# A change to a kernel

A Trainium2 kernel in raw Bass. Each change is traced through the code before it is run; then its result is given, and at the end why.

## The inputs

From the reference program:

~~~python
D_MODEL = 1024
BATCH = 1
SEQ = 512
DEPTH = 2
ROPE_THETA = 10000.0
NORM_EPS = 1e-6
BRANCH_W = D_MODEL // 2
N_BRANCH = 3
GLA_HEADS = 4
GLA_DV = BRANCH_W // GLA_HEADS
GLA_DK = GLA_DV // 2
GLA_RANK = 16
GLA_TAU = 16.0
GLA_CHUNK = 64
GLA_QK_W = GLA_HEADS * GLA_DK
DIFF_HEADS = 4
DIFF_D = BRANCH_W // (2 * DIFF_HEADS)
DIFF_QK_W = DIFF_HEADS * 2 * DIFF_D
DIFF_QBLOCK = 128
DIL_HEADS = 8
DIL_HD = BRANCH_W // DIL_HEADS
DIL_W = DIL_HEADS * DIL_HD
DIL_PATTERNS = ((128, 1), (512, 4), (2048, 16))
DIL_QBLOCK = 64
IN_SPLITS = (
    GLA_QK_W, GLA_QK_W, BRANCH_W, BRANCH_W, GLA_RANK, GLA_RANK,
    DIFF_QK_W, DIFF_QK_W, BRANCH_W, BRANCH_W,
    DIL_W, DIL_W, BRANCH_W, BRANCH_W,
    N_BRANCH * D_MODEL,
)
IN_COLS = sum(IN_SPLITS)
kernel_name = "hybrid_gla_diff_dilated_encoder"
_drawn_inputs = setup_inputs
def setup_inputs(seed: int = 0) -> dict:
    key = jax.random.key(seed)
    ks = jax.random.split(key, 12)
    nrm = jax.random.normal
    return {
        "x": nrm(ks[0], (BATCH, SEQ, D_MODEL), jnp.float32),
        "norm_g": 1.0 + 0.02 * nrm(ks[1], (DEPTH, D_MODEL), jnp.float32),
        "w_in": nrm(ks[2], (DEPTH, D_MODEL, IN_COLS), jnp.float32) * D_MODEL ** -0.5,
        "gla_gate_up": nrm(ks[3], (DEPTH, 2, GLA_RANK, GLA_QK_W), jnp.float32) * GLA_RANK ** -0.5,
        "gla_gate_b": 0.02 * nrm(ks[4], (DEPTH, 2, GLA_QK_W), jnp.float32),
        "gla_norm_g": 1.0 + 0.02 * nrm(ks[5], (DEPTH, GLA_DV), jnp.float32),
        "diff_lambda": 0.1 * nrm(ks[6], (DEPTH, 4, DIFF_D), jnp.float32),
        "diff_norm_g": 1.0 + 0.02 * nrm(ks[7], (DEPTH, 2 * DIFF_D), jnp.float32),
        "w_branch": nrm(ks[8], (DEPTH, N_BRANCH, BRANCH_W, D_MODEL), jnp.float32) * BRANCH_W ** -0.5,
        "w_out": nrm(ks[9], (DEPTH, D_MODEL, D_MODEL), jnp.float32) * D_MODEL ** -0.5,
        "final_norm_g": 1.0 + 0.02 * nrm(ks[10], (D_MODEL,), jnp.float32),
    }
def setup_inputs(seed=0):
    import zlib
    import numpy as np
    out = dict(_drawn_inputs(seed))
    spreads = {}
    factors = {'gla_gate_b': 8.0, 'gla_norm_g': 6.054, 'diff_norm_g': 8.0, 'final_norm_g': 2.918}
    for name, (base, spread) in spreads.items():
        noise = np.random.default_rng([zlib.crc32(name.encode()), seed]).standard_normal(out[name].shape)
        drawn = base * np.exp(spread * noise) if base else spread * noise
        out[name] = __import__('jax').numpy.asarray(drawn.astype(out[name].dtype))
    for name, factor in factors.items():
        out[name] = (out[name] * factor).astype(out[name].dtype)
    return out
~~~

## The kernel

This version passes the check below. Parts that the changes do not touch are left out, as marked.

~~~python
import math
from contextlib import ExitStack
import numpy as np
import concourse.bass as bass
from concourse import mybir
F32 = mybir.dt.float32
F32R = mybir.dt.float32r
U32 = mybir.dt.uint32
ACT = mybir.ActivationFunctionType
ALU = mybir.AluOpType
AX_X = mybir.AxisListType.X
P = 128
DEPTH, S, D = 2, 512, 1024
KT = D // P
QB = S // P
NG = 4
# ... lines 17 to 20 left out
HD = 64
# ... lines 22 to 35 left out
assert sum(LOADS_LAYER) == ROWS_LAYER
SLOT = [1, 2, 0, 3, 0, 1, 2, 3, 0, 1, 2, 3, 0, 1, 2, 0, 3]
VALUES = ["bv", "cv", "av"]
assert len(SLOT) == GU and (GU - 3) % RAW == 2
SPLIT = 4
OUT_SLOT = [3, 1, 2, 0]
# ... lines 42 to 50 stand in the diff
C_GA, C_GD, C_LI, C_DL, NPAR = 0, 1, 2, 4, 260
class Signal:
    def __init__(self, sem, per, credit=0):
        self.sem, self.per, self.credit = sem, per, credit
    def at(self, n, k):
        return self.sem, n * self.per + (self.credit + k)
class Chain:
    def __init__(self, eng, steps, n):
        self.eng, self.steps, self.n, self.k = eng, steps, n, 0
    def did(self, ins):
        ins.then_inc(self.steps.sem, 1)
        self.k += 1
        return self.k
    def need(self, k):
        self.eng.wait_ge(*self.steps.at(self.n, k))
    def last(self):
        self.need(self.k)
# ... lines 68 to 82 left out
def q_of(n, head):
    return 6 * n + head
def high_of(n, head):
# ... lines 86 to 93 stand in the diff
    with ExitStack() as ctx:
        def sb(name, shape, dt=F32):
            return ctx.enter_context(nc.sbuf_tensor(name, shape, dt))
        def bank(name):
            return ctx.enter_context(nc.psum_tensor(name, [P, S], F32))
        def sig(name, per, credit=0):
            return Signal(ctx.enter_context(nc.semaphore(name)), per, credit)
        par = sb("par", [P, C_DL])
        up = sb("up", [P, P + 1])
        sc = sb("sc", [P, 8])
# ... lines 104 to 106 left out
        sums = sb("sums", [P, 16])
        rs = sb("rs", [P, 16])
# ... lines 109 to 114 left out
        ident = sb("ident", [P, P])
        mean = sb("mean", [P, P], F32R)
        big = sb("big", [P, KT, S])
        x, wt = big, big[:, 4:8, :]
        raw, rot = big[:, 0:2, :], big[:, 2:4, :]
        raw_b, rot_b = big[:, 4:6, :], big[:, 6:8, :]
        wt1 = big[:, 0:4, :]
# ... lines 122 to 127 left out
        with nc.sbuf_tensor("group", [P, 3 * NG, S], F32) as group:
# ... lines 129 to 131 left out
        sg = group[:, 3:6, :]
# ... lines 133 to 144 left out
        yh = sb("yh", [P, 3 * NG, S], F32R)
        six = sb("six", [P, 6, S])
        probs, sneg = six[:, 0:4, :], six[:, 4:6, :]
        gates = six[:, :, :].rearrange("p (n g) s -> p n g s", n=2)
        w = sb("w", [P, 2, S])
        za = w
        gstage = sb("gstage", [P, 2, S])
# ... lines 152 to 159 stand in the diff
        obank, mbank = bank("obank"), bank("mbank")
        zbanks = score + turn + [obank, mbank]
# ... lines 162 to 173 left out
        gate_done = sig("gate_done", 1)
        glaatt_done = sig("glaatt_done", 1)
# ... lines 176 to 182 stand in the diff
        xr_done = sig("xr_done", 1)
        rx_ready = sig("rx_ready", 1)
# ... lines 185 to 193 left out
        qk_high = sig("qk_high", 4)
        copied = [sig(f"copied{n}", 4 * 16) for n in range(2)]
# ... lines 196 to 203 stand in the diff
        act_grp = sig("act_grp", 4)
        dve_free = sig("dve_free", len(BY_DVE) * NG)
# ... lines 206 to 218 left out
        b_rotated = sig("b_rotated", 1)
        b_parts = sig("b_parts", 1)
# ... lines 221 to 233 stand in the diff
        mixed = sig("mixed", 8, 2)
        dve_mix = sig("dve_mix", 24)
# ... lines 236 to 243 left out
        c_parts = sig("c_parts", 1)
        pool_grp = sig("pool_grp", 3)
# ... lines 246 to 252 stand in the diff
        x_back = sig("x_back", 16)
        gloaded = [sig(f"gloaded{s}", 4 * 16) for s in range(2)]
        s_out = sig("s_out", 16)
        block = ctx.enter_context(nc.Block())
        def free_of(name, L, i):
            if name in BY_DVE:
                return dve_free.at(L, len(BY_DVE) * i + (BY_DVE.index(name) + 1))
# ... lines 260 to 268 left out
        def ul(k):
            return yh[:, KT + k, :] if k < 4 else yl[:, (3, 4, 5, 9)[k - 4], :]
        def gain_of(n, k):
            return gain[:, n * KT + k:n * KT + k + 1]
        def rows_of(head):
            return slice(HD * head, HD * head + HD)
        def low_parts(eng, t, n, head):
            own, other = rows_of(head), rows_of(1 - head)
            return eng.tensor_tensor(yh[other, q_of(n, head):low_of(n, head) + 1:4, :], t[own, 0:2, :],
# ... lines 278 to 299 stand in the diff
        def _(sp):
            for n in range(4):
                t = slice(2 * n, 2 * n + 2)
                sp.dma_start(x[:, t, :], x_d[:, t, :]).then_inc(s_x[n].sem, 16)
            def unit(L, row, slot):
                sp.dma_start(raw_w[:, slot, :, :], w_d[L * ROWS_LAYER + row, :, :].rearrange(
# ... lines 306 to 323 stand in the diff
                sp.wait_ge(*gstored[0].at(L * NG, 0))
                sp.dma_start(gstage[:, 0, 0:4 * HD], par_d[L, :, C_DL:NPAR]).then_inc(s_par.sem, 16)
                for n in range(RAW if L == 0 else 0, RAW + 1):
                    sp.wait_ge(*split_done.at(L, n + 1 - RAW))
                    unit(L, n, arrival(n)[0])
                if L:
                    sp.wait_ge(*x_ready.at(L, 0))
                    sp.dma_start(xkeep_d, x[:, :, :]).then_inc(x_kept.sem, 16)
                with sp.Fori(0, NG) as i:
                    sp.wait_ge(*soft_ready.at(L * NG + i, 0))
                    sp.dma_start(up[:, :], up_d[L * NG + i, :, :]).then_inc(s_up.sem, 16)
                    for j in range(GU):
# ... lines 336 to 346 stand in the diff
                    if row == BRANCH_ROW + 8:
                        sp.wait_ge(*tile_done.at(L, BRANCH_TILE + 1))
                        if L:
                            sp.wait_ge(*x_kept.at(0, 16))
                        sp.dma_start(x[:, :, :], xkeep_d if L else x_d).then_inc(x_back.sem, 16)
            for h, cols in enumerate(halves):
                for k, n in ((3, 2), (0, 2), (5, 2), (7, 1), (2, 1)):
                    if k >= 3:
                        sp.wait_ge(*out_ready.at(h, k + n - 3))
                    else:
                        sp.wait_ge(*out_pool.at(h, k + n))
                    sp.dma_start(out_d[:, k:k + n, cols], y[:, k:k + n, cols]).then_inc(s_out.sem, 16)
            sp.wait_ge(*s_out.at(0, 16 * 10))
        @block.gpsimd
        def _(pool):
            pool.sem_inc(split_done.sem, RAW)
            def split_high(L, i, n, slot, free):
# ... lines 364 to 368 left out
                pool.tensor_scalar(wh[:, slot, :, :], src, 1.0, 1.0, ALU.mult, ALU.mult).then_inc(pool_high.sem, 1)
            def split_low(L, i, n, slot):
# ... lines 371 to 373 left out
                for k in range(0, KT, KT // 2):
                    half = slice(k, k + KT // 2)
                    ins = pool.tensor_tensor(wl[:, slot, half, :], src[:, half, :], wh[:, slot, half, :].bitcast(F32), ALU.subtract)
# ... lines 377 to 380 left out
            for L in range(DEPTH):
# ... lines 382 to 384 left out
                pool.tensor_scalar(wh[:, OUT_SLOT[0], :, :], raw_w[:, arrival(0)[0], :, :], 1.0, 1.0, ALU.mult, ALU.mult).then_inc(pool_high.sem, 1)
# ... lines 386 to 399 left out
                def tiles(i):
                    G = L * NG + i
                    grp = Chain(pool, pool_grp, G)
                    for u in range(4, GU):
                        if u == 3 + UNIT_TILES.index("m1"):
# ... lines 405 to 410 left out
                            pool.tensor_tensor(raw[:, :, :], raw[:, :, :], rot[:, :, :], ALU.add).then_inc(c_rotated.sem, 1)
# ... lines 412 to 431 left out
                for c in range(12):
                    if c == BRANCH_SLOTS:
                        pool.wait_ge(*ab_normed.at((L + 1) * NG, 0))
                        apart(pool)
                        for k in range(2 * NG):
                            pool.tensor_scalar(yh[:, k, :], y[:, k, :], 1.0, 1.0, ALU.mult, ALU.mult).then_inc(yh_ab.sem, 1)
# ... lines 438 to 442 left out
            for h, cols in enumerate(halves):
                for k in range(3):
                    pool.wait_ge(*rx_ready.at(DEPTH + h, 1))
                    pool.wait_ge(*xg_done.at(0, k + 1))
                    apart(pool)
                    pool.tensor_tensor(y[:, k, cols], x[:, k, cols], rx[:, cols], ALU.mult).then_inc(out_pool.sem, 1)
# ... lines 449 to 455 stand in the diff
            act.dma_start(gain[:, :], gain_d).then_inc(s_gain.sem, 16)
            for n in range(RAW):
# ... lines 458 to 460 left out
            def high_unscaled(n, e):
                act.wait_ge(*x_ready.at(n - 1, e + 1))
                act.activation(uh(e), x[:, e, :], ACT.Copy, scale=gain_of(n, e)).then_inc(uh_ready.sem, 1)
# ... lines 464 to 468 left out
            def rsqrt_of_x(n):
                act.wait_ge(*(xsum_done.at(n - 1, 1) if n else xpart_done.at(0, KT)))
                act.activation(rx, mbank[:, :], ACT.Ln, bias=cst[:, 0:1], scale=P / D).then_inc(act_pre.sem, 1)
                act.wait_ge(*act_pre.at(n, 1))
                act.activation(mbank[:, :], rx, ACT.Exp, scale=-0.5).then_inc(xr_done.sem, 1)
                act.activation(rx, rx, ACT.Exp, scale=-0.5).then_inc(rx_ready.sem, 1)
# ... lines 475 to 483 left out
            for L in range(DEPTH):
                rsqrt_of_x(L)
                def high_scaled(*tiles):
                    for k in tiles:
                        act.wait_ge(*t_ready.at(L, k + 1))
                        act.activation(hh[:, k, :], tbanks[k % 3][:, :], ACT.Copy).then_inc(hh_ready.sem, 1)
# ... lines 490 to 495 left out
                def group(i, first):
# ... lines 497 to 559 left out
                    def high_parts(n):
                        act.wait_ge(*(b_rotated, c_rotated)[n].at(G, 1))
                        t = (w, raw)[n]
                        for head in range(2):
                            own = rows_of(head)
                            act.activation(yh[own, q_of(n, head):high_of(n, head) + 1:2, :], t[own, 0:2, :], ACT.Copy).then_inc(qk_high.sem, 1)
                    def copy_rows(n, tile, head, src):
                        other = rows_of(1 - src)
                        act.dma_start(yh[other, tile(n, head), :].bitcast(F32), yh[rows_of(src), tile(n, head), :].bitcast(F32)).then_inc(copied[n].sem, 16)
# ... lines 569 to 592 left out
                    act.activation(kend[:, :, :], turn[0][:, :].rearrange("p (b c) -> p b c", b=QB), ACT.Copy).then_inc(kend_ready.sem, 1)
                    swap_halves("ck")
                    copy_low(0)
                    def tanh_gate(k, name):
                        have(name)
                        act.activation(sg[:, k, :], proj[T[name] % 2][:, :], ACT.Tanh, scale=0.5).then_inc(tanh_done.sem, 1)
                    def merge_gate(m):
                        have(f"m{m}")
                        act.wait_ge(*gstored[m % 2].at(G, 16 * (m // 2)))
                        free(act.activation(gstage[:, m % 2, :], proj[T[f"m{m}"] % 2][:, :], ACT.Tanh, scale=0.5))
                        act.wait_ge(*free_of(f"m{m}", L, i))
                        act.dma_start(gate_d[i * 6 + m, :, :], gstage[:, m % 2, :]).then_inc(gstored[m % 2].sem, 16)
# ... lines 605 to 624 stand in the diff
                    exp(0)
                    exp(1)
# ... lines 627 to 672 stand in the diff
                with act.Fori(1, NG) as i:
                    group(i, False)
                act.wait_ge(*y_read.at((L + 1) * NG, 0))
                load_gates(0)
                load_gates(1)
                for k in range(2 * NG, 3 * NG):
                    act.activation(yh[:, k, :], y[:, k, :], ACT.Copy).then_inc(yh_c.sem, 1)
# ... lines 680 to 684 left out
                for e in range(KT if L + 1 < DEPTH else KT - 1):
# ... lines 686 to 688 left out
                    elif e < 3:
                        act.wait_ge(*xsq_done.at(DEPTH, e + 1))
                        act.activation(x[:, e, :], x[:, e, :], ACT.Copy, scale=gain_of(DEPTH, e)).then_inc(xg_done.sem, 1)
            act.wait_ge(*xacc_done.at(DEPTH, KT - 6))
            for h, cols in enumerate(halves):
# ... lines 694 to 696 left out
                act.activation(rcol[:, 2 * h:2 * h + 2], last_mean[h][:, 0:2], ACT.Sqrt, bias=cst[:, 0:1], scale=P / D).then_inc(std_done.sem, 1)
                act.wait_ge(*spread.at(h, 2))
                act.activation(rx[:, cols], last_r_copied[h][:, cols], ACT.Copy).then_inc(rx_ready.sem, 1)
        @block.vector
        def _(dve):
            dve.sem_inc(y_read.sem, 1)
            dve.sem_inc(z_read.sem, 6)
            dve.sem_inc(x_ready.sem, 8)
            dve.sem_inc(mixed.sem, 2)
# ... lines 706 to 714 left out
            def add_square(n, e):
# ... lines 716 to 718 left out
                dve.tensor_tensor(six[:, 0, :], six[:, 0, :], six[:, sq_slot(e), :], ALU.add).then_inc(xacc_done.sem, 1)
# ... lines 720 to 726 left out
            for L in range(DEPTH):
# ... lines 728 to 742 left out
                dve.tensor_tensor(turn[1][rows, :], turn[1][rows, :], rx[rows, :], ALU.mult).then_inc(low_scaled.sem, 1)
                dve.wait_ge(*low_scaled.at(L, 1))
                dve.tensor_copy(low[rows, :], turn[1][rows, :]).then_inc(low_rounded.sem, 1)
                dve.wait_ge(*low_rounded.at(L, 1))
                dve.tensor_tensor(low[more, :], turn[1][rows, :], low[rows, :].bitcast(F32), ALU.subtract).then_inc(low_ready.sem, 1)
# ... lines 748 to 757 left out
                def lambda_scales():
# ... lines 759 to 762 left out
                    chain.did(dve.tensor_scalar(sc[:, 3:4], par[:, C_GA:C_GA + 1], 0.5, None, ALU.mult))
                    chain.did(dve.tensor_scalar(sc[:, 4:5], par[:, C_GD:C_GD + 1], par[:, C_LI + 1:C_LI + 2], 0.5, ALU.mult, ALU.mult))
                    chain.last()
                    chain.close()
                    apart(dve)
                def group(i, first):
                    G = L * NG + i
# ... lines 770 to 776 stand in the diff
                        return ins.then_inc(dve_free.sem, 1)
                    dve.wait_ge(*gate_done.at(G, 1))
                    dve.tensor_scalar(rest, turn[0][:, :], up[:, P:P + 1], 0.0, ALU.add, ALU.min).then_inc(min_done.sem, 1)
                    dve.wait_ge(*soft_ready.at(G, 1))
                    grp.did(dve.tensor_tensor(rest, rest, qhat, ALU.subtract))
# ... lines 782 to 796 left out
                    for t, m in ((qhat, 0), (cum, 1), (rest, 1)):
                        ins = dve.tensor_tensor(t, raw[:, m, :], t, ALU.mult)
# ... lines 799 to 805 left out
                    dve.tensor_tensor(w[:, :, :], raw_b[:, :, :], rot_b[:, :, :], ALU.add).then_inc(b_rotated.sem, 1)
                    for head in range(2):
                        dve.wait_ge(*qk_high.at(G, head + 1))
# ... lines 809 to 822 left out
                    dve.tensor_tensor(attsum[:, :], att[:, 0, :], att[:, 1, :], ALU.add).then_inc(att_ready.sem, 1)
                    def row_max(j):
                        dve.wait_ge(*score_done.at(G, j + 1))
                        if j < 8:
                            dve.tensor_reduce(negmax[:, j:j + 1], score[j % 2][:, :], AX_X, ALU.max, negate=True).then_inc(max_ready.sem, 1)
                        else:
                            b = j % 4
# ... lines 830 to 836 stand in the diff
                    silu(1, "bg")
                    dve.wait_ge(*upd_done.at(G, 1))
                    f, b = slice(0, DK), slice(DK, P)
                    def update(n):
                        return (mbank if n % 2 else turn[1])[:, (n // 2) * DV:(n // 2 + 1) * DV]
                    for n in range(NC - 1):
# ... lines 843 to 845 left out
                        dve.scalar_tensor_tensor(state[f, n + 1, :], state[f, n, :], decay[f, n:n + 1], update(n)[f, :], ALU.mult, ALU.add)
                        ins = dve.scalar_tensor_tensor(state[b, r - 1, :], state[b, r, :], decay[b, r:r + 1], update(r)[b, :], ALU.mult, ALU.add)
# ... lines 848 to 872 stand in the diff
                            dve.wait_ge(*exp_done.at(G, c + 1))
                            grp.did(dve.reciprocal(rs[:, a:a + 2], sums[:, a:a + 2]))
                            grp.last()
                            dve.tensor_scalar(rs[:, c:c + 1], rs[:, c:c + 1], sc[:, 2:3], None, ALU.mult).then_inc(rs_ready.sem, 1)
                        else:
                            j = u + 4
                            dve.wait_ge(*exp_done.at(G, j + 1))
# ... lines 880 to 900 stand in the diff
                            dve.tensor_tensor(sq_low, mbank[:, :], sq_high.bitcast(F32), ALU.subtract).then_inc(sq_low_done.sem, 1)
# ... lines 902 to 940 stand in the diff
                with dve.Fori(1, NG) as i:
                    group(i, False)
                for k in range(3 * NG):
                    dve.wait_ge(*high_of_y(L, k))
                    dve.tensor_tensor(yl[:, k, :], y[:, k, :], yh[:, k, :].bitcast(F32), ALU.subtract).then_inc(yl_ready.sem, 1)
                mix = Chain(dve, dve_mix, L)
                for d in range(KT):
                    dve.wait_ge(*gloaded[d % 2].at(L, 16 * (d // 2 + 1)))
                    for g in range(3):
# ... lines 950 to 956 left out
                        dve.scalar_tensor_tensor(dst, gates[:, d % 2, g, :], 1.0, zbanks[zt % 6][:, :], ALU.add, ALU.mult).then_inc(z_read.sem, 1)
# ... lines 958 to 967 left out
                for e in range(KT if L + 1 < DEPTH else KT - 1):
                    dve.wait_ge(*tile_done.at(L, OUT_TILE + e + 1))
                    dve.scalar_tensor_tensor(x[:, e, :], proj[e % 2][:, :], 0.5, x[:, e, :], ALU.mult, ALU.add).then_inc(x_ready.sem, 1)
# ... lines 971 to 977 left out
            def last_update(h):
                dve.wait_ge(*tile_done.at(DEPTH - 1, OUT_TILE + KT + h))
                dve.scalar_tensor_tensor(x[:, KT - 1, halves[h]], last_out[h][:, halves[h]], 0.5, x[:, KT - 1, halves[h]],
                                         ALU.mult, ALU.add).then_inc(x_ready.sem, 1)
            def last_inverse(h):
                dve.wait_ge(*std_done.at(h, 1))
                dve.reciprocal(rcol[:, 2 * h:2 * h + 2], rcol[:, 2 * h:2 * h + 2]).then_inc(inv_done.sem, 1)
# ... lines 985 to 998 left out
        def _(pe):
# ... lines 1000 to 1018 left out
            for L in range(DEPTH):
# ... lines 1020 to 1026 left out
                def first_values():
                    def part(b, k, x_part, w_part, start, stop):
# ... lines 1029 to 1060 left out
                def group(i, first):
# ... lines 1062 to 1078 left out
                    def fill(steps):
                        nonlocal filled
                        while steps:
                            tile, k = divmod(filled, KT)
                            n = min(steps, KT - k)
                            project(FILLERS[tile], range(k, k + n))
                            filled, steps = filled + n, steps - n
# ... lines 1086 to 1131 left out
                    def scores(p):
                        if p == 0:
                            pe.wait_ge(*copied[0].at(G, 64))
                            pe.wait_ge(*att_ready.at(G, 1))
                        elif p < 5:
                            pe.wait_ge(*exp_done.at(G, 2 * p))
                        else:
                            pe.wait_ge(*max_ready.at(G, 2 * p))
                        if p == 4:
                            pe.wait_ge(*copied[1].at(G, 64))
# ... lines 1142 to 1159 stand in the diff
                                last = pe.matmul(dst, v[:, k, cols], weights[k], start=(k == 0), stop=(k == QB - 1))
                        last.then_inc(out_done.sem, 1)
                    def mean_of(dst, n):
                        pe.wait_ge(*sq_low_done.at(G, n))
                        pe.matmul(dst[:, :], mean[:, :], sq_high, start=True, stop=False)
                        pe.matmul(dst[:, :], mean[:, :], sq_low, start=False, stop=True).then_inc(out_done.sem, 1)
# ... lines 1166 to 1168 left out
                    fill(5)
                    pe.wait_ge(*state_ready.at(G, 1))
                    for b in range(QB):
                        t = slice(P * b, P * b + P)
                        pe.matmul(obank[:, t], v[:, b, 0:DV], attsum[:, t], start=(b == 0), stop=False, skip_group_check=True)
                        for n in (2 * b, 2 * b + 1):
# ... lines 1175 to 1212 stand in the diff
                with pe.Fori(0, 2) as half:
                    for c in range(6):
                        pe.wait_ge(*split_done.at(L, half * 6 + (BRANCH_ROW + c + 1)))
                        for is_low in range(2):
                            for zt in (2 * c, 2 * c + 1):
                                if not is_low:
                                    pe.wait_ge(*z_read.at(L, half * 12 + (zt - 5)))
# ... lines 1220 to 1277 left out
def tables():
    half = HD // 2
    inv = (1.0 / THETA ** (np.arange(0, HD, 2, dtype=np.float32) / HD)).astype(np.float32)
    ang = np.arange(S, dtype=np.float32)[:, None] * inv[None, :]
    lane = np.arange(P) % half
# ... lines 1283 to 1289 stand in the diff
    logs = np.where(count > 0, np.log(np.maximum(count, 1)), -1e30).astype(np.float32)
    t = np.arange(S) % CH
    cmask = np.ones((P, S), np.float32)
    cmask[:DK, t == 0] = 0
    cmask[DK:, t == CH - 1] = 0
    a, b = np.arange(P)[:, None], np.arange(P)[None, :]
# ... lines 1296 to 1305 left out
    at = columns()
# ... lines 1307 to 1324 left out
    for half in range(2):
# ... lines 1326 to 1350 left out
def kernel(x, norm_g, w_in, gla_gate_up, gla_gate_b, gla_norm_g, diff_lambda, diff_norm_g, w_branch, w_out, final_norm_g):
# ... lines 1352 to 1354 left out
        np.asarray(a) for a in (x, norm_g, w_in, gla_gate_up, gla_gate_b, gla_norm_g, diff_lambda, diff_norm_g, w_branch,
                                w_out, final_norm_g))
    cos, sin, lmask, cmask, gmask, ident = tables()
    arrays = {
        "x_t": np.ascontiguousarray(x.reshape(S, KT, P).transpose(2, 1, 0)),
        "weights": stream(w_in, w_branch, w_out),
        "params": parameters(gla_norm_g, diff_lambda, diff_norm_g),
        "decay_w": decay_projections(gla_gate_up, gla_gate_b),
# ... lines 1363 to 1374 stand in the diff
~~~

## The check

Each version is built for the chip and then run in the instruction-level simulator with its race detector on. The run must end, and the outputs must be finite and agree with the reference within bounds. A version can fail by a data race, a semaphore race, a deadlock, NaN or inf, wrong values, a read of memory that it has not written, or a refusal by the build. The simulator fills memory that was never written with NaN and refuses most reads of bytes that still belong to an earlier tile. The race detector takes semaphore waits and drains, with what follows from them, as order. Queue order serves between TensorE's matmuls and transposes, except in the row-tile case below; on another engine it does not order a compute instruction's write after an earlier compute instruction's read, whatever the distance. It also counts as data races, when nothing orders them, two engines on one PSUM bank and 32-partition quadrant, reads included; two matmuls from different row tiles of one tiling mode into one bank and quadrant; and two Pool instructions in which different Q7 cores both read or both write the same 16 partitions, the cores being counted from each operand's start partition. A wait on an engine's compute instruction covers its earlier compute instructions. Most reads of SBUF or PSUM bytes last written under another tensor's name are refused, padding included.

## Change 1, to the kernel above

~~~diff
--- before.py
+++ after.py
@@ -42,9 +42,10 @@
 BRANCH_SLOTS = 3
 LAYER_TILES = 1 + NG * NT + 24 + 8
 BRANCH_TILE, OUT_TILE = 1 + NG * NT, 1 + NG * NT + 24
-VIA = list(range(4,8))
-BY_PE = [u for u in range(12) if u not in VIA]
-PAIRS = len(VIA) // 2
+UNITS = 12
+PAIRS = UNITS // 2
+PAIR_BUFFERS = 3
+ROWS_AHEAD = 2 * P + 32
 FILLERS = ["cg", "m0", "m1", "m2", "m3", "m4", "m5"]
 BY_DVE = ["ag", "bg", "cg"]
 BY_ACT = [n for n in TILES if n not in BY_DVE]
@@ -86,8 +87,10 @@
     return 6 * n + 2 + head
 def low_of(n, head):
     return 6 * n + 4 + head
-def steps_of_weights():
-    return sum(2 if u in VIA else 3 for u in range(4)) + sum(1 for u in range(4, 12) if u not in VIA)
+def query_block(t, b):
+    return t.rearrange("p (m a n i) -> p m a n i", m=2, a=4, n=2)[:, b // 2, :, b % 2, :]
+def rows_past(b):
+    return 2 * P * (b // 2) + 32 * (b % 2)
 def unit_of(j):
     return j // 2 if j < 8 else j - 4
 def build(nc, x_d, w_d, par_d, up_d, gain_d, cos_d, sin_d, lmask_d, cmask_d, gmask_d, ident_d, out_d, gate_d, xkeep_d, turned_d):
@@ -152,8 +155,9 @@
         cos = sb("cos", [P, S])
         sin = sb("sin", [P, S])
         cmask = sb("cmask", [P, S])
-        lmask = sb("lmask", [P, 2 * S - P])
+        lmask = sb("lmask", [P, S + ROWS_AHEAD])
         gmask = sb("gmask", [P, 2, P], U32)
+        pair_spare = sb("pair_spare", [P, 2, S])
         proj = [bank("proj0"), bank("proj1")]
         score = [bank("score0"), bank("score1")]
         turn = [bank("turn0"), bank("turn1")]
@@ -176,7 +180,6 @@
         kturn_done = sig("kturn_done", 1)
         upd_done = sig("upd_done", 1)
         score_done = sig("score_done", 16)
-        turn_done = sig("turn_done", len(BY_PE))
         out_done = sig("out_done", 5)
         act_free = sig("act_free", len(BY_ACT) * NG, 2)
         xsq_done = sig("xsq_done", KT)
@@ -196,8 +199,7 @@
         tanh_done = sig("tanh_done", 3)
         kend_ready = sig("kend_ready", 1)
         exp_done = sig("exp_done", 16)
-        wt_ready = sig("wt_ready", len(BY_PE), 1)
-        scaled = sig("scaled", len(VIA))
+        scaled = sig("scaled", UNITS)
         sq_done = sig("sq_done", 2)
         sq_high_done = sig("sq_high_done", 2)
         r_done = sig("r_done", 1)
@@ -221,13 +223,12 @@
         att_ready = sig("att_ready", 1)
         state_ready = sig("state_ready", 1)
         max_ready = sig("max_ready", 16)
-        w_ready = sig("w_ready", len(BY_PE))
-        rs_ready = sig("rs_ready", len(VIA))
-        turned_32 = sig("turned_32", len(VIA))
+        rs_ready = sig("rs_ready", UNITS)
+        turned_32 = sig("turned_32", UNITS)
         y_read = sig("y_read", 3, 1)
         sq_low_done = sig("sq_low_done", 2)
         s_mean = sig("s_mean", 0)
-        dve_grp = sig("dve_grp", 15 + steps_of_weights())
+        dve_grp = sig("dve_grp", 23)
         ab_normed = sig("ab_normed", 1)
         yl_ready = sig("yl_ready", 3 * NG)
         z_read = sig("z_read", 24, 6)
@@ -246,7 +247,8 @@
         out_pool = sig("out_pool", 3)
         pool_high = sig("pool_high", ROWS_LAYER)
         sent = [sig(f"sent{m}", 16) for m in range(PAIRS)]
-        back = sig("back", PAIRS * 64)
+        back_b = sig("back_b", 2 * 64)
+        back_c = sig("back_c", 4 * 64)
         swapped = sig("swapped", 2 * 64)
         gstored = [sig(f"gstored{s}", 3 * 16, 16) for s in range(2)]
         x_kept = sig("x_kept", 16)
@@ -278,22 +280,14 @@
                                      yh[own, q_of(n, head):high_of(n, head) + 1:2, :].bitcast(F32), ALU.subtract)
         def by_quarter(t, n):
             return t.rearrange("p n s -> p (n s)").rearrange("p (c k n j) -> p k c n j", c=4, k=QB, n=2)[:, :, :, n, :]
-        def paired(t):
-            return t.rearrange("p k s -> p (k s)").rearrange("p (m k e) -> p m k e", m=2, k=QB)
+        def by_pair(t):
+            return t.rearrange("p k s -> p (k s)").rearrange("p (m a e) -> p m a e", m=2, a=4)
+        def keys_of(t, k):
+            return t.rearrange("p k s -> p (k s)").rearrange("p (a k e) -> p a k e", a=8, k=QB)[:, :, k, :]
+        def in_eighths(t):
+            return t.rearrange("p (a e) -> p a e", a=8)
         def pair_buffer(m):
-            return group[:, 8:10, :] if m == 1 else w
-        def by_token(t, b):
-            pair = t[:, 2 * P * (b // 2):2 * P * (b // 2) + 2 * P]
-            return pair.rearrange("p (a n j) -> p a n j", a=4, n=2)[:, :, b % 2, :]
-        def tokens(t, b):
-            return t[:, P * b:P * b + P].rearrange("p (a j) -> p a j", a=4)
-        def weights_used(G, u):
-            return turned_32.at(G, VIA.index(u) + 1) if u in VIA else w_ready.at(G, BY_PE.index(u) + 1)
-        def w_free(G, u):
-            if u in VIA:
-                m = VIA.index(u) // 2
-                return sent[m - 2].at(G, 16) if m >= 2 else turn_done.at(G, len([n for n in BY_PE if n < u]))
-            return turn_done.at(G, BY_PE.index(u - 2) + 1)
+            return (w, group[:, 8:10, :], pair_spare)[m % PAIR_BUFFERS]
         def apart(eng):
             eng.sem_inc(s_passed.sem, 1)
         @block.sync
@@ -306,18 +300,19 @@
                     "p (t c) -> p t c", c=P)).then_inc(loaded[slot].sem, 16)
             def send(G, m):
                 sp.wait_ge(*turned_32.at(G, 2 * m + 2))
-                sp.dma_start(turned_d[m, :, :, :].rearrange("x p j -> p x j"), pair_buffer(m)[:, :, :].rearrange("p n s -> p (n s)").rearrange(
-                    "p (x j) -> p x j", j=64)).then_inc(sent[m].sem, 16)
+                sp.dma_start(turned_d[m, :, :], pair_buffer(m)[:, :, :].rearrange("p n s -> p (n s)")).then_inc(sent[m].sem, 16)
             def bring(G, m):
-                u = VIA[2 * m]
-                if u == 4:
+                if m == 2:
                     sp.wait_ge(*c_parts.at(G, 1))
                     apart(sp)
+                if m == 4:
+                    sp.wait_ge(*out_done.at(G, 3))
+                    apart(sp)
                 sp.wait_ge(*sent[m].at(G, 16))
-                weights = paired(wt1 if u < 8 else wt)
+                weights = by_pair(wt1 if m in (2, 3) else wt)
                 for c in range(4):
-                    sp.dma_start(weights[32 * c:32 * c + 32, u % 4 // 2, :, :].rearrange("i k (a j) -> i (k a) j", j=64),
-                                 turned_d[m, QB * c:QB * c + QB, :, :].rearrange("x (a i) j -> i (x a) j", i=32)).then_inc(back.sem, 16)
+                    sp.dma_start(weights[32 * c:32 * c + 32, m % 2, :, :],
+                                 turned_d[m, :, :].rearrange("(a i) (c e) -> i c a e", a=4, c=4)[:, c, :, :]).then_inc((back_b if m < 2 else back_c).sem, 16)
             for L in range(DEPTH):
                 sp.wait_ge(*y_read.at(L * NG, 0))
                 sp.dma_start(par[:, :], par_d[L, :, 0:C_DL]).then_inc(s_par.sem, 16)
@@ -336,11 +331,20 @@
                         last = 4 + j - RAW if j >= RAW else 4 + max(n for n in range(GU) if n % RAW == j) - GU
                         sp.wait_ge(*split_done.at(L, i * GU + (last + 1)))
                         unit(L, i * GU + (4 + j), arrival(4 + j)[0])
+                        if j == 14:
+                            send(L * NG + i, 0)
                         if j == 15:
-                            send(L * NG + i, 0)
+                            bring(L * NG + i, 0)
                     send(L * NG + i, 1)
-                    bring(L * NG + i, 0)
                     bring(L * NG + i, 1)
+                    send(L * NG + i, 2)
+                    bring(L * NG + i, 2)
+                    send(L * NG + i, 3)
+                    bring(L * NG + i, 3)
+                    send(L * NG + i, 4)
+                    bring(L * NG + i, 4)
+                    send(L * NG + i, 5)
+                    bring(L * NG + i, 5)
                 for row in range(BRANCH_ROW + RAW, ROWS_LAYER):
                     sp.wait_ge(*split_done.at(L, row - RAW + 1))
                     unit(L, row, arrival(row)[0])
@@ -449,7 +453,6 @@
         @block.scalar
         def _(act):
             act.sem_inc(act_free.sem, 2)
-            act.sem_inc(wt_ready.sem, 1)
             act.sem_inc(soft_ready.sem, 1)
             for s in range(2):
                 act.sem_inc(gstored[s].sem, 16)
@@ -605,20 +608,13 @@
                     def exp(j):
                         act.wait_ge(*max_ready.at(G, j + 1))
                         if j >= 4:
-                            act.wait_ge(*weights_used(G, unit_of(j - 4)))
+                            act.wait_ge(*turned_32.at(G, unit_of(j - 4) + 1))
                         src, k = (score[j % 2][:, :], 1.0) if j < 8 else (sneg[:, j % 2, :], -1.0)
                         act.activation(probs[:, j % 4, :], src, ACT.Exp, bias=negmax[:, j:j + 1], scale=k,
                                        accum_out=sums[:, j:j + 1]).then_inc(exp_done.sem, 1)
-                    def turned(u):
-                        act.wait_ge(*turn_done.at(G, BY_PE.index(u) + 1))
-                        if u == 8:
-                            act.wait_ge(*out_done.at(G, 3))
-                        part = wt[:, :, u * P:u * P + P] if u < 4 else paired(wt)[:, u % 4 // 2, :, u % 2 * P:u % 2 * P + P]
-                        act.activation(part, turn[u % 2][:, :].rearrange("p (k q) -> p k q", k=QB),
-                                       ACT.Copy).then_inc(wt_ready.sem, 1)
                     def scale(u):
                         j = 2 * u if u < 4 else u + 4
-                        act.wait_ge(*rs_ready.at(G, VIA.index(u) + 1))
+                        act.wait_ge(*rs_ready.at(G, u + 1))
                         act.activation(probs[:, j % 4, :], probs[:, j % 4, :], ACT.Copy, scale=rs[:, j:j + 1]).then_inc(scaled.sem, 1)
                     tanh_gate(0, "ag")
                     tanh_gate(1, "bg")
@@ -627,46 +623,45 @@
                     for u in range(4):
                         exp(2 * u + 2)
                         exp(2 * u + 3)
+                        scale(u)
                         if u == 0:
                             high_parts(1)
                             act.wait_ge(*out_done.at(G, 1))
                             act.activation(mbank[:, :], obank[:, :], ACT.Square).then_inc(sq_done.sem, 1)
                             act.activation(sq_high, obank[:, :], ACT.Square).then_inc(sq_high_done.sem, 1)
-                        turned(u)
-                        if u == 0:
                             copy_high(1)
                             tanh_gate(2, "cg")
                         if u == 1:
                             copy_low(1)
                         if u >= 2:
                             merge_gate(u - 2)
+                    scale(4)
+                    exp(10)
+                    scale(5)
+                    exp(11)
+                    scale(6)
+                    exp(12)
+                    scale(7)
+                    exp(13)
                     act.wait_ge(*out_done.at(G, 3))
                     act.activation(sqb[:, :], obank[:, :], ACT.Square).then_inc(sq_done.sem, 1)
                     act.wait_ge(*out_done.at(G, 2))
                     act.activation(sq_high, obank[:, :], ACT.Square).then_inc(sq_high_done.sem, 1)
-                    scale(4)
-                    exp(10)
-                    scale(5)
-                    exp(11)
                     merge_gate(2)
-                    scale(6)
-                    exp(12)
-                    scale(7)
-                    exp(13)
+                    scale(8)
+                    exp(14)
+                    scale(9)
+                    exp(15)
+                    scale(10)
+                    scale(11)
+                    merge_gate(3)
                     act.wait_ge(*out_done.at(G, 2))
                     grp.did(act.activation(rr[:, 0, :], mbank[:, :], ACT.Ln, bias=cst[:, 0:1]))
                     act.wait_ge(*out_done.at(G, 4))
                     grp.did(act.activation(rr[:, 1, :], obank[:, :], ACT.Ln, bias=cst[:, 0:1]))
                     grp.last()
                     act.activation(rr[:, :, :], rr[:, :, :], ACT.Exp, scale=-0.5).then_inc(r_done.sem, 1)
-                    turned(8)
-                    turned(9)
-                    merge_gate(3)
-                    exp(14)
-                    exp(15)
-                    turned(10)
                     merge_gate(4)
-                    turned(11)
                     merge_gate(5)
                     grp.close()
                 group(0, True)
@@ -770,7 +765,6 @@
                     grp = Chain(dve, dve_grp, G)
                     dve.wait_ge(*up_rounded.at(G, 1))
                     dve.tensor_tensor(up_low[:, :], up[:, 0:P], up_high[:, :].bitcast(F32), ALU.subtract).then_inc(up_ready.sem, 1)
-                    dve.wait_ge(*wt_ready.at(G, 0))
                     def have(name):
                         dve.wait_ge(*tile_done.at(L, i * NT + (T[name] + 2)))
                     def free(ins):
@@ -830,7 +824,7 @@
                             if j >= 10:
                                 dve.wait_ge(*exp_done.at(G, j - 1))
                             apart(dve)
-                            dve.tensor_tensor_reduce(sneg[:, j % 2, :], score[j % 2][:, :], lmask[:, S - P - P * b:2 * S - P - P * b], -1.0, 3.0e38,
+                            dve.tensor_tensor_reduce(sneg[:, j % 2, :], score[j % 2][:, :], lmask[:, ROWS_AHEAD - rows_past(b):S + ROWS_AHEAD - rows_past(b)], -1.0, 3.0e38,
                                                      ALU.add, ALU.min, negmax[:, j:j + 1]).then_inc(max_ready.sem, 1)
                     row_max(0)
                     row_max(1)
@@ -848,25 +842,6 @@
                         if n < NC - 2:
                             grp.did(ins)
                     ins.then_inc(state_ready.sem, 1)
-                    def weights(u):
-                        if u < 4:
-                            if u >= 2:
-                                dve.wait_ge(*w_free(G, u))
-                            a, c = 2 * u, 2 * u + 1
-                            dve.wait_ge(*exp_done.at(G, c + 1))
-                            grp.did(dve.reciprocal(rs[:, a:a + 2], sums[:, a:a + 2]))
-                            grp.last()
-                            grp.did(dve.tensor_scalar(rs[:, c:c + 1], rs[:, c:c + 1], sc[:, 2:3], None, ALU.mult))
-                            grp.did(dve.tensor_scalar(w[:, u % 2, :], probs[:, a % 4, :], rs[:, a:a + 1], None, ALU.mult))
-                            grp.last()
-                            dve.scalar_tensor_tensor(w[:, u % 2, :], probs[:, c % 4, :], rs[:, c:c + 1], w[:, u % 2, :],
-                                                     ALU.mult, ALU.add).then_inc(w_ready.sem, 1)
-                        else:
-                            j = u + 4
-                            dve.wait_ge(*exp_done.at(G, j + 1))
-                            grp.did(dve.reciprocal(rs[:, j:j + 1], sums[:, j:j + 1]))
-                            grp.last()
-                            dve.tensor_scalar(probs[:, j % 4, :], probs[:, j % 4, :], rs[:, j:j + 1], None, ALU.mult).then_inc(w_ready.sem, 1)
                     def inverse(u):
                         if u < 4:
                             a, c = 2 * u, 2 * u + 1
@@ -880,21 +855,22 @@
                             dve.reciprocal(rs[:, j:j + 1], sums[:, j:j + 1]).then_inc(rs_ready.sem, 1)
                     def turn_32(u):
                         j = 2 * u if u < 4 else u + 4
-                        dve.wait_ge(*scaled.at(G, VIA.index(u) + 1))
+                        dve.wait_ge(*scaled.at(G, u + 1))
                         if u < 4:
-                            dve.wait_ge(*rs_ready.at(G, VIA.index(u) + 1))
+                            dve.wait_ge(*rs_ready.at(G, u + 1))
                             grp.did(dve.scalar_tensor_tensor(probs[:, j % 4, :], probs[:, (j + 1) % 4, :], rs[:, j + 1:j + 2], probs[:, j % 4, :],
                                                              ALU.mult, ALU.add))
                             grp.last()
-                        if u >= 2:
-                            dve.wait_ge(*w_free(G, u))
-                        dve.transpose(by_quarter(pair_buffer(VIA.index(u) // 2)[:, :, :], u % 2), probs[:, j % 4, :].rearrange("p (k c j) -> p k c j", k=QB, c=4)).then_inc(turned_32.sem, 1)
+                        if u % 2 == 0 and u // 2 >= PAIR_BUFFERS:
+                            dve.wait_ge(*sent[u // 2 - PAIR_BUFFERS].at(G, 16))
+                        dve.transpose(by_quarter(pair_buffer(u // 2)[:, :, :], u % 2), probs[:, j % 4, :].rearrange("p (k c j) -> p k c j", k=QB, c=4)).then_inc(turned_32.sem, 1)
                     dve.wait_ge(*b_parts.at(G, 1))
+                    inverse(0)
                     row_max(2)
                     row_max(3)
-                    weights(0)
+                    turn_32(0)
                     for u in range(1, 4):
-                        weights(u)
+                        inverse(u)
                         if u == 1:
                             dve.wait_ge(*sq_done.at(G, 1))
                             dve.wait_ge(*sq_high_done.at(G, 1))
@@ -902,39 +878,33 @@
                             dve.scalar_tensor_tensor(y[:, i, :], obank[:, :], sc[:, 3:4], sg[:, 0, :], ALU.mult, ALU.mult).then_inc(y_read.sem, 1)
                         row_max(2 * u + 2)
                         row_max(2 * u + 3)
+                        turn_32(u)
                         if u == 1:
                             silu(2, "cg")
-                    inverse(4)
-                    row_max(10)
-                    turn_32(4)
+                    for u in range(4, 8):
+                        inverse(u)
+                        row_max(u + 6)
+                        turn_32(u)
                     dve.wait_ge(*sq_done.at(G, 2))
                     dve.wait_ge(*sq_high_done.at(G, 2))
                     dve.tensor_tensor(sq_low, sqb[:, :], sq_high.bitcast(F32), ALU.subtract).then_inc(sq_low_done.sem, 1)
                     dve.scalar_tensor_tensor(y[:, NG + i, :], obank[:, :], sc[:, 4:5], sg[:, 1, :], ALU.mult, ALU.mult).then_inc(y_read.sem, 1)
-                    inverse(5)
-                    row_max(11)
-                    turn_32(5)
-                    inverse(6)
-                    row_max(12)
-                    row_max(13)
-                    turn_32(6)
-                    inverse(7)
-                    turn_32(7)
-                    weights(8)
+                    inverse(8)
                     row_max(14)
-                    weights(9)
+                    turn_32(8)
+                    inverse(9)
                     row_max(15)
+                    turn_32(9)
+                    inverse(10)
+                    turn_32(10)
+                    inverse(11)
+                    turn_32(11)
                     dve.wait_ge(*r_done.at(G, 1))
                     dve.wait_ge(*y_read.at(G, 2))
                     grp.did(dve.tensor_tensor(y[:, i, :], y[:, i, :], rr[:, 0, :], ALU.mult))
                     dve.tensor_tensor(y[:, NG + i, :], y[:, NG + i, :], rr[:, 1, :], ALU.mult).then_inc(ab_normed.sem, 1)
-                    weights(10)
-                    weights(11)
                     dve.wait_ge(*out_done.at(G, 5))
-                    h0, h1 = rows_of(0), rows_of(1)
-                    for b in range(QB):
-                        dve.scalar_tensor_tensor(tokens(y[h0, 2 * NG + i, :], b), by_token(mbank[h0, :], b), 0.5, tokens(sg[h0, 2, :], b), ALU.mult, ALU.mult)
-                    dve.scalar_tensor_tensor(y[h1, 2 * NG + i, :], mbank[h1, :], 0.5, sg[h1, 2, :], ALU.mult, ALU.mult).then_inc(y_read.sem, 1)
+                    dve.scalar_tensor_tensor(y[:, 2 * NG + i, :], mbank[:, :], 0.5, sg[:, 2, :], ALU.mult, ALU.mult).then_inc(y_read.sem, 1)
                     dve.wait_ge(*y_read.at(G, 3))
                     grp.close()
                 group(0, True)
@@ -1142,18 +1112,9 @@
                         n = p // 4
                         for half in range(2):
                             head, b = (half, p) if n == 0 else ((p - 4) // 2, 2 * (p % 2) + half)
-                            q = slice(P * b, P * b + P)
-                            pe.matmul(score[half][:, :], yh[:, q_of(n, head), q], yh[:, high_of(n, head), :], start=True, stop=False)
-                            pe.matmul(score[half][:, :], yh[:, q_of(n, head), q], yh[:, low_of(n, head), :], start=False, stop=True).then_inc(score_done.sem, 1)
-                    def turn_weights(u):
-                        turned = BY_PE.index(u)
-                        pe.wait_ge(*w_ready.at(G, turned + 1))
-                        if turned >= 2:
-                            pe.wait_ge(*wt_ready.at(G, turned - 1))
-                        for k in range(QB):
-                            part = w[:, u % 2, P * k:P * k + P] if u < 4 else probs[:, u % 4, P * k:P * k + P]
-                            last = pe.transpose(turn[u % 2][:, P * k:P * k + P], part, ident[:, :])
-                        last.then_inc(turn_done.sem, 1)
+                            queries = query_block(yh[:, q_of(n, head), :], b)
+                            pe.matmul(score[half][:, :], queries, yh[:, high_of(n, head), :], start=True, stop=False)
+                            pe.matmul(score[half][:, :], queries, yh[:, low_of(n, head), :], start=False, stop=True).then_inc(score_done.sem, 1)
                     def values(*products):
                         for k in range(QB):
                             for dst, cols, weights in products:
@@ -1175,38 +1136,28 @@
                             t = slice(CH * n, CH * n + CH)
                             last = pe.matmul(obank[:, t], state[:, n, :], qhat[:, t], start=False, stop=(n == NC - 1), skip_group_check=True)
                     last.then_inc(out_done.sem, 1)
-                    turn_weights(0)
                     for u in range(1, 4):
                         scores(u + 1)
                         fill(5)
                         if u == 1:
                             mean_of(mbank, 1)
-                        turn_weights(u)
-                    fill(3)
-                    pe.wait_ge(*wt_ready.at(G, 4))
-                    values((obank[:, :], slice(P, 2 * P), [wt[:, k, :] for k in range(QB)]))
                     scores(5)
+                    fill(5)
+                    scores(6)
+                    fill(5)
+                    pe.wait_ge(*y_read.at(G, 1))
+                    pe.wait_ge(*back_b.at(G, 2 * 64))
+                    values((in_eighths(obank[:, :]), slice(P, 2 * P), [keys_of(wt, k) for k in range(QB)]))
+                    scores(7)
                     fill(6)
                     pe.wait_ge(*y_read.at(G, 2))
                     mean_of(obank, 2)
-                    scores(6)
-                    fill(4)
-                    scores(7)
-                    fill(3)
-                    turn_weights(8)
-                    fill(2)
-                    turn_weights(9)
-                    fill(8)
-                    turn_weights(10)
-                    fill(2)
-                    turn_weights(11)
-                    fill(4)
+                    fill(16)
                     assert filled == KT * len(FILLERS)
                     pe.wait_ge(*r_done.at(G, 1))
-                    pe.wait_ge(*back.at(G, PAIRS * 64))
-                    pe.wait_ge(*wt_ready.at(G, len(BY_PE)))
-                    values((mbank[0:HD, :].rearrange("p (m e) -> p m e", m=2), slice(2 * P, 2 * P + HD), [paired(wt1)[:, :, k, :] for k in range(QB)]),
-                           (mbank[HD:P, :].rearrange("p (m e) -> p m e", m=2), slice(2 * P + HD, 3 * P), [paired(wt)[:, :, k, :] for k in range(QB)]))
+                    pe.wait_ge(*back_c.at(G, 4 * 64))
+                    values((in_eighths(mbank[0:HD, :]), slice(2 * P, 2 * P + HD), [keys_of(wt1, k) for k in range(QB)]),
+                           (in_eighths(mbank[HD:P, :]), slice(2 * P + HD, 3 * P), [keys_of(wt, k) for k in range(QB)]))
                 group(0, True)
                 with pe.Fori(1, NG) as i:
                     group(i, False)
@@ -1283,7 +1234,8 @@
     sign = np.where(np.arange(P) % HD < half, -1.0, 1.0).astype(np.float32)
     cos = np.cos(ang)[:, lane].T
     sin = np.sin(ang)[:, lane].T * sign[:, None]
-    ahead = np.arange(P)[:, None] + (S - P) - np.arange(2 * S - P)[None, :]
+    row = 64 * (np.arange(P) // 32) + np.arange(P) % 32
+    ahead = row[:, None] + ROWS_AHEAD - np.arange(S + ROWS_AHEAD)[None, :]
     count = np.zeros(ahead.shape, np.int64)
     for window, dil in PATTERNS:
         count += (ahead % dil == 0) & (np.abs(ahead) // dil <= window // (2 * dil))
@@ -1363,12 +1315,12 @@
         "gains": np.ascontiguousarray(np.concatenate([norm_g, final_norm_g[None]]).reshape((DEPTH + 1) * KT, P).T),
         "cos_t": cos, "sin_t": sin, "lmask_t": lmask, "cmask_t": cmask, "gmask_t": gmask, "ident_t": ident,
     }
-    nc = bacc.Bacc("TRN2", target_bir_lowering=False, num_devices=1, dynamic_dma_scratch_size=8192)
+    nc = bacc.Bacc("TRN2", target_bir_lowering=False, num_devices=1, dynamic_dma_scratch_size=4096)
     args = [nc.dram_tensor(n, a.shape, mybir.dt.from_np(a.dtype), kind="ExternalInput").ap() for n, a in arrays.items()]
     out = nc.dram_tensor("out_t", (P, KT, S), F32, kind="ExternalOutput").ap()
     gate_scratch = nc.dram_tensor("gate_scratch", (3 * KT, P, S), F32, kind="Internal").ap()
     x_scratch = nc.dram_tensor("x_scratch", (P, KT, S), F32, kind="Internal").ap()
-    turn_scratch = nc.dram_tensor("turn_scratch", (PAIRS, 16, P, 64), F32, kind="Internal").ap()
+    turn_scratch = nc.dram_tensor("turn_scratch", (PAIRS, P, 2 * S), F32, kind="Internal").ap()
     build(nc, *args, out, gate_scratch, x_scratch, turn_scratch)
     r = run(nc, [arrays], core_ids=[0])
     return np.ascontiguousarray(r.results[0]["out_t"].transpose(2, 1, 0)).reshape(1, S, D)
~~~

### Trace

1. Hunks in order.
 - Constants: `VIA`/`BY_PE` go; `UNITS = 12`, `PAIRS = 6`, `PAIR_BUFFERS = 3`, `ROWS_AHEAD = 288`.
 - Helpers: `query_block`, `rows_past` replace `steps_of_weights`.
 - SBUF: `lmask` is 800 columns wide, `pair_spare` [P,2,512] is new. DMA scratch falls from 8192 to 4096.
 - Semaphores: `turn_done`, `wt_ready`, `w_ready` go; `scaled`, `rs_ready`, `turned_32` count 12; `dve_grp` counts 23; `back` splits into `back_b` (128) and `back_c` (256).
 - Views: `by_pair`, `keys_of`, `in_eighths`, `pair_buffer(m)` = w, group[8:10], pair_spare in rotation.
 - SP: `send`/`bring` for six pairs, the first inside the unit loop.
 - ACT: `turned` goes, `scale` serves all units, and the tail is reordered.
 - DVE: `weights` goes, `inverse`/`turn_32` serve all units; the last product is one instruction.
 - PE: `turn_weights` goes, queries are permuted, the `values` operands change.
 - Tables and DRAM: `ahead` is rebuilt; `turn_scratch` is (6,128,1024).

2. Space. `pair_spare` adds 2·512·4 = 4096 bytes per partition. `lmask` loses 96·4 = 384. The scratch gives back 4096. Net −384, and no printed DMA is issued from Pool. Closed.

3. Query order and mask. `query_block` gives row 32a+i of block b the query 256(b//2)+64a+32(b%2)+i. The table has `row = 64 * (p // 32) + p % 32`. The slice starts at 288 − rows_past(b), so ahead = row + rows_past − s, the true distance. For b=3, rows_past = 288 and the slice is 0:512; for b=0 it is 288:800. Both fit. The stationary operand is [128, 4, 32], 128 columns with partitions from dim 0; element steps along a partition are what the Trainium skill's SBUF page allows. The builder's own check of a 3-D stationary is not printed.

4. Do the weights return in natural order? DVE transposes 32×32 blocks, so buffer[32a+j, 256c+64k+32n+i] = probs[32a+i, 128k+32c+j]. `send` copies rows as they are. `bring` with `"(a i) (c e) -> i c a e"` puts at partition 32c+j, pair m%2, block a, column 64k+32n+i the weight for key 128k+32c+j and query 256(m%2)+64a+32n+i. `keys_of` reads position 256A+64k+e with A = 4(m%2)+a, which is query 64A+e. Partition 32c+j with chunk k matches `v[:, k, cols]`. The output through `in_eighths` is natural, so dropping `by_token` is right. Units 4–7 are head 0 (`wt1`), units 8–11 head 1 (`wt`), as `values` expects.

5. Counts. Old `dve_grp`: 15 + 12 + 4 = 31. New: for u<4 one `did` in `inverse` and one in `turn_32`, 8 in all; u≥4 has none. 15+8 = 23. `back_b`: 2 pairs·4 DMAs·16 = 128; `back_c`: 256. PE fills: printed 5+15+5+5+6+16 = 52, the old printed ones 5+15+3+6+4+3+2+8+2+4 = 52. The assertion is unchanged.

6. Probability slots. Does `exp(4)` overwrite slot 0 too soon? It waits `turned_32` for unit 0. `exp(10)` reuses slot 2 of j=6 and waits for unit 3; `exp(15)` waits for unit 7. `scale(u)` waits `rs_ready`, which follows `exp_done`. In `turn_32` the in-place sum is followed by `grp.last()` before the transpose. No hole.

7. Cross-engine order, first units. DVE: `inverse(0)` needs exp_done 2; row_max(2),(3) need scores(1); `turn_32(0)` needs `scaled` 1, issued by ACT after exp(3), which needs row_max(3), already earlier on DVE. u=1: row_max(4),(5) precede `turn_32(1)`, and ACT runs exp(4), exp(5), scale(1). Same shape to u=3. Middle: `scale(6)`, `exp(12)`: rs_ready 7 from `inverse(6)` (exp_done 11), max_ready 13 from row_max(12) after scores(6). `turn_32(6)` also waits `sent[0]`. ACT waits `out_done` 3 only after exp(13), and none of its inputs need scores(7). Tail: row_max(14) follows scores(7), which follows `values`; scale(8) needs `inverse(8)`, exp_done 13. No cycle among the three.

8. Does SP close a cycle, now that PE waits `back_b` mid-group? `send(0)` follows unit j=14, `bring(0)` j=15, `send(1)` j=16. The assertion leaves RAW among 3, 4, 6, 12; the 4+j loads after an initial RAW+1 units give RAW=3. Then j=14 waits for the split of unit 15, j=16 for that of unit 17. Unit n takes `SLOT[n - 1]`: unit 15 takes `SLOT[14] = 2`, last held by index 10, and unit 17 takes `SLOT[16] = 3`, last held by index 11. `3 + UNIT_TILES.index("cg")` with fourteen tiles in filler order would make these cg and m0. Four fill steps lie in left-out lines, so filled is 24 after u=3 (m1 complete) and 34 after scores(6) and its fill (m2 complete at 32). Thus both splits can finish before PE reaches `back_b`. Steps 32–33 start m3 and need `merge_gate(1)`, which ACT issues at u=3. If Pool split unit 18's high part before unit 17's low, m2 would be needed, which is complete at step 32, so this would not lock; those Pool lines are left out.

9. Buffer reuse. w: units 0,1, then 6,7 after `sent[0]`. group[8:10]: units 2,3, then 8,9 after `sent[1]`. pair_spare: units 4,5, then 10,11 after `sent[2]`. The early write of w is after `b_parts`, as `weights(0)` was. The early write of group[8:10] at `turn_32(2)` follows the DVE wait on `sq_done` 1, thus `out_done` 1, when the linear-attention matmuls have finished; the rest of that region's names are left out.

10. `wt`. It aliases raw_b/rot_b; `bring(0)` waits `sent[0]`, hence `turned_32` 2, after DVE summed raw_b and rot_b. Pairs 4,5 overwrite it after `out_done` 3, when PE has read pairs 0,1. `wt1` keeps the `c_parts` wait. Into the next group: PE waits `back_c`, DVE waits `out_done` 5, so all sends and brings of pairs have landed; that also covers `turned_d` reuse and the dropped `wt_ready.at(G, 0)` wait.

11. PSUM. obank: `values` waits y_read 1; `mean_of(obank, 2)` waits y_read 2 and sq_low_done 2. mbank: the last `values` waits `r_done`. Score banks: scores(5..7) wait max_ready 10, 12, 14, after DVE has read. The `out_done` order stays 1 to 5.

12. Weighing. Layout, counts, slots and reuse all close. The riskiest new access is `bring(0)`/`bring(1)` into `wt` with PE waiting `back_b` mid-group; the fills before it, at step 24 after u=3, leave no cycle on the printed lines. The residue is unseen Pool ordering and unseen aliases. The forecast is a pass.

Verdict before the run: it passes the check (chance of passing: 73 in 100).

### Result

The version was refused by the build.

~~~text
AssertionError: matmul: the stationary operand (lhsT) lowers to [[6144, 128], [64, 4], [1, 32]], which must be a [K, M] pattern with exactly one free dimension (got 3 dims including the partition dim); slice or rearrange lhsT so its free dims merge (the compiler back end: "RHS AP can only have one free dimension")
  line 968, in build: @block.tensor
  line 1161, in _: group(0, True)
  line 1127, in group: scores(0)
  line 1116, in scores: pe.matmul(score[half][:, :], queries, yh[:, high_of(n, head), :], start=True, stop=False)
~~~

## Trying a fix

The build stops in `scores(0)`, at the first `pe.matmul` of `queries`. Its stationary operand lowers to `[[6144, 128], [64, 4], [1, 32]]`: 6144 = 12 * 512 is a row of `yh`, and `query_block` picks four runs of 32 columns, 64 apart. The gap forbids merging, while lhsT may have one free dimension. The change set this off by replacing the plain slice `P * b:P * b + P`. This repair takes a one-dimensional query block, a matching mask and weights that still reach the products in natural query order. Restoring the slice moves block parity n outside a: query = 256m + 128n + 32a + i. So here the transposed buffer becomes (c n k i), and the returned weights (m n a k i). Step-2 queries would also have one free dimension, but need strided transpose output; contiguous blocks keep both simple.

~~~diff
--- before.py
+++ after.py
@@ -46,5 +46,5 @@
 PAIRS = UNITS // 2
 PAIR_BUFFERS = 3
-ROWS_AHEAD = 2 * P + 32
+ROWS_AHEAD = S - P
 FILLERS = ["cg", "m0", "m1", "m2", "m3", "m4", "m5"]
 BY_DVE = ["ag", "bg", "cg"]
@@ -88,8 +88,6 @@
 def low_of(n, head):
     return 6 * n + 4 + head
-def query_block(t, b):
-    return t.rearrange("p (m a n i) -> p m a n i", m=2, a=4, n=2)[:, b // 2, :, b % 2, :]
 def rows_past(b):
-    return 2 * P * (b // 2) + 32 * (b % 2)
+    return P * b
 def unit_of(j):
     return j // 2 if j < 8 else j - 4
@@ -248,6 +246,6 @@
         pool_high = sig("pool_high", ROWS_LAYER)
         sent = [sig(f"sent{m}", 16) for m in range(PAIRS)]
-        back_b = sig("back_b", 2 * 64)
-        back_c = sig("back_c", 4 * 64)
+        back_b = sig("back_b", 2 * 128)
+        back_c = sig("back_c", 4 * 128)
         swapped = sig("swapped", 2 * 64)
         gstored = [sig(f"gstored{s}", 3 * 16, 16) for s in range(2)]
@@ -280,11 +278,11 @@
                                      yh[own, q_of(n, head):high_of(n, head) + 1:2, :].bitcast(F32), ALU.subtract)
         def by_quarter(t, n):
-            return t.rearrange("p n s -> p (n s)").rearrange("p (c k n j) -> p k c n j", c=4, k=QB, n=2)[:, :, :, n, :]
+            return t.rearrange("p n s -> p (n s)").rearrange("p (c n k j) -> p k c n j", c=4, n=2, k=QB)[:, :, :, n, :]
         def by_pair(t):
-            return t.rearrange("p k s -> p (k s)").rearrange("p (m a e) -> p m a e", m=2, a=4)
+            return t.rearrange("p k s -> p (k s)").rearrange("p (m n a e) -> p m n a e", m=2, n=2, a=4)
         def keys_of(t, k):
-            return t.rearrange("p k s -> p (k s)").rearrange("p (a k e) -> p a k e", a=8, k=QB)[:, :, k, :]
-        def in_eighths(t):
-            return t.rearrange("p (a e) -> p a e", a=8)
+            return t.rearrange("p k s -> p (k s)").rearrange("p (a k e) -> p a k e", a=16, k=QB)[:, :, k, :]
+        def in_sixteenths(t):
+            return t.rearrange("p (a e) -> p a e", a=16)
         def pair_buffer(m):
             return (w, group[:, 8:10, :], pair_spare)[m % PAIR_BUFFERS]
@@ -312,6 +310,7 @@
                 weights = by_pair(wt1 if m in (2, 3) else wt)
                 for c in range(4):
-                    sp.dma_start(weights[32 * c:32 * c + 32, m % 2, :, :],
-                                 turned_d[m, :, :].rearrange("(a i) (c e) -> i c a e", a=4, c=4)[:, c, :, :]).then_inc((back_b if m < 2 else back_c).sem, 16)
+                    for n in range(2):
+                        sp.dma_start(weights[32 * c:32 * c + 32, m % 2, n, :, :],
+                                     turned_d[m, :, :].rearrange("(a i) (c n e) -> i c n a e", a=4, c=4, n=2)[:, c, n, :, :]).then_inc((back_b if m < 2 else back_c).sem, 16)
             for L in range(DEPTH):
                 sp.wait_ge(*y_read.at(L * NG, 0))
@@ -1113,5 +1112,5 @@
                         for half in range(2):
                             head, b = (half, p) if n == 0 else ((p - 4) // 2, 2 * (p % 2) + half)
-                            queries = query_block(yh[:, q_of(n, head), :], b)
+                            queries = yh[:, q_of(n, head), P * b:P * b + P]
                             pe.matmul(score[half][:, :], queries, yh[:, high_of(n, head), :], start=True, stop=False)
                             pe.matmul(score[half][:, :], queries, yh[:, low_of(n, head), :], start=False, stop=True).then_inc(score_done.sem, 1)
@@ -1147,6 +1146,6 @@
                     fill(5)
                     pe.wait_ge(*y_read.at(G, 1))
-                    pe.wait_ge(*back_b.at(G, 2 * 64))
-                    values((in_eighths(obank[:, :]), slice(P, 2 * P), [keys_of(wt, k) for k in range(QB)]))
+                    pe.wait_ge(*back_b.at(G, 2 * 128))
+                    values((in_sixteenths(obank[:, :]), slice(P, 2 * P), [keys_of(wt, k) for k in range(QB)]))
                     scores(7)
                     fill(6)
@@ -1156,7 +1155,7 @@
                     assert filled == KT * len(FILLERS)
                     pe.wait_ge(*r_done.at(G, 1))
-                    pe.wait_ge(*back_c.at(G, 4 * 64))
-                    values((in_eighths(mbank[0:HD, :]), slice(2 * P, 2 * P + HD), [keys_of(wt1, k) for k in range(QB)]),
-                           (in_eighths(mbank[HD:P, :]), slice(2 * P + HD, 3 * P), [keys_of(wt, k) for k in range(QB)]))
+                    pe.wait_ge(*back_c.at(G, 4 * 128))
+                    values((in_sixteenths(mbank[0:HD, :]), slice(2 * P, 2 * P + HD), [keys_of(wt1, k) for k in range(QB)]),
+                           (in_sixteenths(mbank[HD:P, :]), slice(2 * P + HD, 3 * P), [keys_of(wt, k) for k in range(QB)]))
                 group(0, True)
                 with pe.Fori(1, NG) as i:
@@ -1235,5 +1234,5 @@
     cos = np.cos(ang)[:, lane].T
     sin = np.sin(ang)[:, lane].T * sign[:, None]
-    row = 64 * (np.arange(P) // 32) + np.arange(P) % 32
+    row = np.arange(P)
     ahead = row[:, None] + ROWS_AHEAD - np.arange(S + ROWS_AHEAD)[None, :]
     count = np.zeros(ahead.shape, np.int64)
~~~

The stationary operand is again one run of 128 columns, and the mask is the passing version's. Each returned n half is a three-dimensional copy, and block 8m + 4n + a starts at query 32 times its index, so output is natural. Eight DMAs a pair give counts of 256 and 512. `lmask` grows to 896 columns, making the space change zero against the passing kernel. Aliases and Pool order in left-out lines remain the main risk, since the refusal hid everything later. Chance of passing: 66 in 100.

The patched version read memory that it had not written, or went out of bounds.

~~~text
RuntimeError: Attempt to read data for sbuf tensor yl (id: 30) accessed memory that's potentially conflicting with
  - group (line 129, 
~~~

### A second try, on top of the first

The first fault is gone: the stationary slice builds, and the run now shows another that it hid. The message, cut after `group (line 129,`, reports a read of `yl` on bytes conflicting with `group`. Likely those bytes hold `sq_high` and `sq_low`, whose alias lines are left out. Formerly `turn_32(6)`, the first turn into `group[:, 8:10, :]`, followed `row_max(12)`, hence scores(6), issued behind `mean_of(obank, 2)`. Change 1 makes `turn_32(8)` rewrite it after `row_max(14)`, which needs only scores(7), issued before that mean. Waiting for `out_done` 4 restores the order; `turn_32(2)` is already behind the first mean through scores(3). Likewise the first return into `wt1` used to follow the second `sq_low`; `bring(2)` no longer does, so it gets a wait on `sq_low_done` 2 in case `sqb` lies there.

~~~diff
--- before.py
+++ after.py
@@ -303,4 +303,5 @@
                 if m == 2:
                     sp.wait_ge(*c_parts.at(G, 1))
+                    sp.wait_ge(*sq_low_done.at(G, 2))
                     apart(sp)
                 if m == 4:
@@ -891,4 +892,5 @@
                     inverse(8)
                     row_max(14)
+                    dve.wait_ge(*out_done.at(G, 4))
                     turn_32(8)
                     inverse(9)
~~~

The second mean needs `y_read` 2 and `sq_low_done` 2, both issued by DVE before `turn_32(8)`, and its fills end at step 40, so the new DVE wait closes no cycle. `bring(2)` holds back only what SP issues after it; `back_b` is complete before the second squares. ACT's second squares follow `out_done` 3, hence `sent[1]`. No count or size changes. The cut message and unseen aliases leave a real chance that another tensor is meant. Chance of passing: 62 in 100.

The patched version passed the check.

The run confirms that the pair of waits, with the contiguous query blocks, passes the check; the patched version was not run on a chip. Both waits guess at left-out alias lines. The one before `turn_32(8)` plausibly cures the second fault. The one on `sq_low_done` in `bring(2)` was not tested alone, and no printed line shows a need for it, so it may be surplus order. Given up: the change's query order, four copies a pair (now eight), and the overlap of pair 2's return, and those queued behind it, with the second squares.

## Why change 1 failed

The deciding rule is the build's own: the free dimensions of a matmul's stationary operand must merge into one. The plain slice `q = slice(P * b, P * b + P)` had met it before the change.

The second fault falls under a rule of the check: most reads of bytes last written under another tensor's name are refused. A name laid over a region is safe only while its last reader comes before the next writer under the other name. The wait on `sent[1]` guards `group[:, 8:10, :]` against its own copy out, and says nothing of a reader under `yl`. The order of the score products had supplied that, and change 1 moved `mean_of(obank, 2)` behind scores(7). That the squares are the data in question is likely, since their alias lines are left out.

On a chip. The build refuses this version, so no program exists and nothing reaches a chip.

The trace in hindsight. Step 3 went wrong first. It saw the operand, "The stationary operand is [128, 4, 32]", and closed it with "element steps along a partition are what the Trainium skill's SBUF page allows". That page's operand layout gives the encoding in general, which could not settle how many free dimensions the build accepts in a matmul's stationary operand. The step then named the builder's check as not printed, and step 12 did not count it as a risk. Writing out the pairs before the run shows two free dimensions where the removed lines had one.

Step 9 left a gap next, if the squares are indeed the data. It examined the early write of group[8:10] at `turn_32(2)` and left that region's names open, but for the later write it asked only for `sent[1]`. Comparing the queues before and after the change shows `mean_of(obank, 2)` moving from before scores(6) to after scores(7), while `turn_32(8)` writes the region again. Step 12 nevertheless wrote that "Layout, counts, slots and reuse all close", though it kept unseen aliases as residue.

The counts of steps 2 and 5 recheck for the failing version: −384 bytes, 23 steps, 52 fill steps. The patched version widens `lmask` again, so its space change is zero. The index algebra of steps 3 and 4 holds too.

To carry over. When a change regroups the stationary operand of a matmul, write out its [step, count] pairs and check that the free dimensions merge into one. When it also moves writes to a shared region, list the readers under each name that may lie there, and check the order of the last reader before each new write.
